# A change to a kernel

A Trainium2 kernel in raw Bass. Each change is traced through the code before it is run; then its result is given, and at the end why.

## The inputs

From the reference program:

~~~python
D_MODEL = 1024
BATCH = 1
SEQ = 256
DEPTH = 2
GRID_W = 64
CTX_LEN = 256
EPS = 1e-6
N_MOD = 9
DN_HEADS = 4
DN_HEAD_DIM = 128
DN_WIDTH = DN_HEADS * DN_HEAD_DIM
CONV_WIDTH = 3
DN_CHUNK = 64
DIFF_HEADS = 4
DIFF_QK_DIM = 64
DIFF_V_DIM = 2 * DIFF_QK_DIM
DIFF_WIDTH = DIFF_HEADS * DIFF_V_DIM
Q_BLOCK = 128
ROPE_BASE = 10000.0
RET_HEADS = 8
RET_KEY_DIM = D_MODEL // RET_HEADS
RET_VALUE_DIM = 2 * RET_KEY_DIM
RET_V_WIDTH = RET_HEADS * RET_VALUE_DIM
RET_CHUNK = 64
D_FF = 2816
N_AB_LAYERS = (DEPTH + 1) // 2
N_RET_LAYERS = DEPTH // 2
AB_SIZES = [DN_WIDTH] * 4 + [2 * DN_HEADS] * 2 + [DIFF_WIDTH] * 3
AB_IN = sum(AB_SIZES)
RET_SIZES = [RET_HEADS * RET_KEY_DIM] * 2 + [RET_V_WIDTH] * 2
RET_IN = sum(RET_SIZES)
kernel_name = "hybrid_deltanet_diffattn_retention_macaron_dit"
F32 = jnp.float32
~~~

The reference program's inputs, by name, type and shape:

~~~text
x: float32 [1, 256, 1024]
c: float32 [1, 1024]
ctx: float32 [1, 256, 1024]
c_ctx: float32 [1024]
ada_w: float32 [2, 1024, 9216]
ada_b: float32 [2, 9216]
norm_w: float32 [2, 3, 1024]
final_norm_w: float32 [1024]
ffn_w_in: float32 [2, 2, 1024, 5632]
ffn_w_out: float32 [2, 2, 2816, 1024]
ab_w_in: float32 [1, 1024, 3600]
ab_conv_w: float32 [1, 3, 1536]
dn_A_log: float32 [1, 2, 4]
dn_dt_bias: float32 [1, 2, 4]
dn_norm_w: float32 [1, 128]
diff_lambda: float32 [1, 4, 64]
diff_subln_w: float32 [1, 128]
ab_w_out: float32 [1, 1024, 1024]
ret_w_in: float32 [1, 1024, 6144]
ret_decay_logit: float32 [1, 2, 8]
ret_w_out: float32 [1, 2048, 1024]
~~~

## The kernel

This version passes the check below. Parts that the changes do not touch are left out, as marked.

~~~python
import math
import numpy as np
import concourse.bass as bass
from concourse import mybir
F32 = mybir.dt.float32
F32R = mybir.dt.float32r
BF16 = mybir.dt.bfloat16
ALU = mybir.AluOpType
ACT = mybir.ActivationFunctionType
AX = mybir.AxisListType
P = 128
D = 1024
KD = D // P
SEQ = 256
T = 2 * SEQ
NT = T // P
FF = 2816
NF = FF // P
FA, FB = 12, 10
# ... lines 20 to 23 left out
CTX, LAT = slice(0, SEQ), slice(SEQ, T)
NEG = -1.0e30
LEVELS = 7
C_ID, C_ONE, C_TRIF, C_TRIB, C_CUTF, C_CUTB = range(6)
# ... lines 28 to 37 left out
    tok = np.arange(SEQ)
# ... lines 39 to 58 left out
class Tally:
    def __init__(self, sem):
        self.sem, self.n, self.i, self.k = sem, 0, 0, 0
    def inc(self, instruction, by=1):
        instruction.then_inc(self.sem, by)
        self.n += by
    def now(self):
        return self.n + self.i * self.k
    def enter(self, i, k):
        self.i, self.k, self.at = i, k, self.n
    def wait_by(self, eng):
        eng.wait_ge(self.sem, self.now())
    def leave(self, rounds):
        assert self.n - self.at == self.k, (self.n, self.at, self.k)
        self.n = self.at + rounds * self.k
        self.i = self.k = 0
def stages(names):
    return {name: n + 1 for n, name in enumerate(names)}
def build(nc, a):
    sems = {}
    def sem(name):
        if name not in sems:
            sems[name] = nc.alloc_semaphore(name)
        return sems[name]
# ... lines 83 to 85 left out
    def put(name, shape, dt=F32, at=None):
        size = int(np.prod(shape[1:])) * (2 if dt == BF16 else 4)
        if at is None:
            at = cursor[0]
            cursor[0] += (size + 31) // 32 * 32
            assert cursor[0] <= end, (name, cursor[0], end)
        return nc.alloc_sbuf_tensor_at(name, shape, dt, offset=at), at
    x, _ = put("x", [P, KD, T])
    h_parts, at_h = put("h_parts", [P, 2, KD, T], F32R)
    h_lo, h_hi = h_parts[:, 0], h_parts[:, 1]
    first_squares, _ = put("first_squares", [P, KD, T], at=at_h)
    w_raw = [put(f"w_raw{i}", [P, 2048])[0] for i in range(2)]
    w_hi, w_lo = [None, None], [None, None]
    w_hi[0], at_ring = put("w_hi0", [P, 2048], F32R)
    w_lo[0], _ = put("w_lo0", [P, 2048], F32R)
    w_hi[1], _ = put("w_hi1", [P, 2048], F32R)
    w_lo[1], _ = put("w_lo1", [P, 2048], F32R)
    ada_w, at_ada = put("ada_w", [P, 2, D])
    silu_c, _ = put("silu_c", [P, 2, D])
    ada_product, _ = put("ada_product", [P, D], BF16)
    at_r = cursor[0]
    cursor[0] += 72 * 1024
    sil, at_sil = put("sil", [P, 2, T])
    prod, at_prod = put("prod", [P, 2, T])
    const, _ = put("const", [P, NCONST])
    mcol, _ = put("mcol", [P, 2, NADA])
    mbias, _ = put("mbias", [P, NADA])
    norm_g, _ = put("norm_g", [P, 7, KD])
    mod, _ = put("mod", [P, 6, 3, 2, KD])
    mod_tmp, _ = put("mod_tmp", [P, 2, KD])
    conv_w, _ = put("conv_w", [P, 12, 3])
    vecs, _ = put("vecs", [P, 8])
    gate_in, _ = put("gate_in", [P, 2, 32])
    small, _ = put("small", [P, 512])
    hid_parts, _ = put("hid_parts", [P, 2, FA, T], F32R, at=at_r)
    hid_lo, hid_hi = hid_parts[:, 0], hid_parts[:, 1]
    ada00, _ = put("ada00", [P, KD, 2, D], at=at_r)
    w_hi.append(put("w_hi2", [P, 2048], F32R, at=at_r + 56 * 1024)[0])
    w_lo.append(put("w_lo2", [P, 2048], F32R, at=at_r + 48 * 1024)[0])
    idle_tile, _ = put("idle_tile", [P, T], BF16, at=at_r + 64 * 1024)
    one_column, _ = put("one_column", [P, 1], at=at_r + 65 * 1024)
    c_cols = small[:, 440:440 + 2 * KD]
    KB = 1024
    dn, _ = put("dn", [P, 4, DNH, T], at=at_r)
    df, _ = put("df", [P, 2 * DFH, T], at=at_r + 32 * KB)
    df_v, _ = put("df_v", [P, NT, DFH, P], at=at_r + 56 * KB)
    df_o, _ = put("df_o", [P, NT, DFH, P], at=at_r + 64 * KB)
    k_tok, _ = put("k_tok", [P, NT, DNH, P], at=at_r + 32 * KB)
    v_tok, _ = put("v_tok", [P, NT, DNH, P], at=at_r + 40 * KB)
    k_sq, _ = put("k_sq", [P, NT, DNH, P], at=at_r + 48 * KB)
    q_sq, _ = put("q_sq", [P, DNH, T], at=at_r + 16 * KB)
# ... lines 137 to 139 left out
    for c in range(2):
        s0 = spots[10 * c:10 * c + 10]
# ... lines 142 to 155 left out
    levels, _ = put("levels", [P, LEVELS * P], at=at_ring + 28 * KB)
    g_rest, g_exps = (small[:, n:n + 64].rearrange("p (w n) -> p w n", w=2) for n in (160, 224))
    dn_o, _ = put("dn_o", [P, NT, DNH, P], at=at_r + 16 * KB)
    y_dn, _ = put("y_dn", [P, DNH, T], at=at_r)
    o_sq, _ = put("o_sq", [P, NT * DNH, P], at=at_r + 8 * KB)
    df_sq, _ = put("df_sq", [P, NT * DFH, P], at=at_r)
    y_df, _ = put("y_df", [P, DFH, T], at=at_h + 24 * KB)
    rq, _ = put("rq", [P, RH, SEQ], at=at_r)
    rk, _ = put("rk", [P, RH, T], at=at_r + 8 * KB)
    rv, _ = put("rv", [P, NT, 2 * D], at=at_r + 24 * KB)
    rg, _ = put("rg", [P, RH, 2, 256], at=at_r + 56 * KB)
    ry_span, _ = put("ry_span", [P, 4, 16, SEQ], F32R, at=at_r + 8 * KB)
    ry_parts = ry_span[:, 0:4:3]
    ry_lo, ry_hi = ry_span[:, 0], ry_span[:, 3]
    rc, _ = put("rc", [P, 8 * SEQ], at=at_ada)
    r_decay = [put(f"r_decay{i}", [P, 6 * P], at=(at_ada + 8 * KB, at_h)[i])[0] for i in range(2)]
# ... lines 172 to 177 stand in the diff
        return const[:, i * P:(i + 1) * P]
    ident, ones = c_(C_ID), c_(C_ONE)
    def over(ap, n):
        return ap.unsqueeze(1).to_broadcast([P, n, ap.shape[1]])
    def spread(ap, n):
        return ap.unsqueeze(2).to_broadcast([P, ap.shape[1], n])
    runs = []
# ... lines 185 to 199 stand in the diff
    run("diff", 6, 2048, tiles("w_ab", 0))
    run("ab", 1, D, lambda r: a["w_ab16"])
    run("conv", 6, 2048, tiles("w_ab", 6))
# ... lines 203 to 205 left out
    ffn_runs(2)
    run("retg", 8, 2048, tiles("w_ret_t", 0))
    run("retq", 4, 2048, tiles("w_ret", 0))
# ... lines 209 to 215 stand in the diff
    def walk(eng, name, body, tallies=(), skip=0, unrolled=False):
        _, s0, n, _, _ = R[name]
        looped = 0 if unrolled else (n - 2 - skip) // 2
        for r in range(skip):
            body(s0 + r, (s0 + r) % 2, r, ELEMS[s0 + r + 2])
        if looped >= 2:
            with eng.Fori(0, looped) as i:
                for t, k in tallies:
                    t.enter(i, k)
                for b in range(2):
                    r = skip + 2 * i + b
                    body(s0 + r, (s0 + skip + b) % 2, r, ELEMS[s0 + skip + b])
                for t, k in tallies:
                    t.leave(looped)
            first = skip + 2 * looped
        else:
            first = skip
        for r in range(first, n):
            s = s0 + r
            body(s, s % 2, r, ELEMS[s + 2] if s + 2 < STEPS else 0)
    raw_ready = [sem(f"raw_ready{i}") for i in range(2)]
    hi_ready = sem("hi_ready")
    lo_ready = sem("lo_ready")
    step_done = sem("step_done")
    acc_free = sem("acc_free")
# ... lines 241 to 243 left out
    hidden_lo = sem("hidden_lo")
# ... lines 245 to 247 left out
    root_done = sem("root_done")
    inverse_done = sem("inverse_done")
    rstd_done = sem("rstd_done")
# ... lines 251 to 256 left out
    ada_dot = sem("ada_dot")
    loaded = sem("loaded")
    c_silu = sem("c_silu")
# ... lines 260 to 266 stand in the diff
    for n in norms[1:]:
        squares_before[n] = count
        count += TAIL if n in SEAMS else KD
    seam_made, seam_placed, seam_squared = sem("seam_made"), sem("seam_placed"), sem("seam_squared")
    seam_summed, seam_rooted, seam_inverse, seam_spread = (sem(f"seam_{n}") for n in ("summed", "rooted", "inverse", "spread"))
# ... lines 272 to 278 left out
    ups_before = {}
    count = 0
    for j in range(4):
        for part, nf in (("a", FA), ("b", FB)):
# ... lines 283 to 285 left out
    ADA_START = 2 * KD
# ... lines 287 to 289 left out
    ada00_ready = [sem(f"ada00_ready{k}") for k in range(KD)]
    idle_set, even_squared, odd_squared = sem("idle_set"), sem("even_squared"), sem("odd_squared")
    pair_summed = sem("pair_summed")
# ... lines 293 to 298 stand in the diff
        def scale_and_shift(k):
            sp.dma_start(first_weights(k), a["ada00"][k]).then_inc(ada00_ready[k], 16)
        sp.dma_start(c_cols, a["c_cols"]).then_inc(c_cols_loaded, 16)
        for i in range(KD // 2):
            sp.dma_start(x[:, 2 * i:2 * i + 2], a["xT"][:, 2 * i:2 * i + 2]).then_inc(x_loaded[i], 16)
        weights(0)
        scale_and_shift(0)
        sp.dma_start(silu_c[:, 0, :], a["c_ctx"].partition_broadcast(P)).then_inc(c_loaded, 16)
        sp.dma_start(silu_c[:, 1, :], a["c"][0, :].partition_broadcast(P)).then_inc(c_loaded, 16)
# ... lines 308 to 311 left out
        for name, s0, n, elems, source in runs:
            def load(s, slot, r):
                sp.wait_ge(lo_ready, s - 1)
                src = source(r)
                sp.dma_start(w_raw[slot][:, 0:elems], src).then_inc(raw_ready[slot], 16)
            first = 2 if s0 == 0 else 0
            m = (n - first) // 2
            if m >= 2:
                with sp.Fori(0, m) as i:
                    for b in range(2):
                        load(s0 + first + 2 * i + b, (s0 + first + b) % 2, first + 2 * i + b)
# ... lines 323 to 333 stand in the diff
            if wait:
                pool.wait_ge(ada_dot, 2 * t - 2)
            index = t - ADA_START
# ... lines 337 to 339 left out
        for dst, key in ((conv_w[:], "conv_w"), (vecs[:, 0:1], "dn_norm"), (vecs[:, 1:2], "subln")):
            pool.dma_start(dst, a[key]).then_inc(loaded, 16)
        pool.dma_start(const[:, 2 * P:], a["const"][:, 2 * P:]).then_inc(loaded, 16)
        pool.dma_start(gate_in[:, 0, :], a["a_log"][0, :].partition_broadcast(P)).then_inc(loaded, 16)
        pool.dma_start(gate_in[:, 1, :], a["dt_bias"][0, :].partition_broadcast(P)).then_inc(loaded, 16)
        pool.dma_start(small[:, 0:16], a["ret_decay"][0, :].partition_broadcast(P)).then_inc(loaded, 16)
        pool.dma_start(small[:, 64:320], a["lam"][0, :].partition_broadcast(P)).then_inc(loaded, 16)
# ... lines 347 to 356 left out
        pool_retention(pool)
    S_U3, S_RO = R["up3a"][1], R["retout"][1]
    for n, at in enumerate((24, 40)):
# ... lines 360 to 367 stand in the diff
        if freed is not None:
            act.wait_ge(step_done, freed)
        elif not (isinstance(s, int) and s < 3):
            act.wait_ge(step_done, s - 1)
        act.activation(w_hi[parts_of(s, slot)][:, 0:elems], w_raw[slot][:, 0:elems], ACT.Copy).then_inc(hi_ready, 1)
    def act_up(act, name, cols):
        n = cols.stop - cols.start
        u0 = ups_before[name] - ups_before["up3a"]
        def body(s, slot, r, ahead):
            act.wait_ge(step_done, s + 1)
            if cols == LAT:
                act.activation(sil[:, slot, :].rearrange("p (u t) -> p u t", u=2), ps[:, 2 * slot:2 * slot + 2, CTX],
                               ACT.Copy).then_inc(lat_copied, 1)
            else:
# ... lines 382 to 399 stand in the diff
        return 0 if norm == "n00" else KD // 2 + whole.index(norm) - 1
    def act_square(act, norm, r, slot, cols):
        n = cols.stop - cols.start
# ... lines 403 to 405 left out
        act.activation(out, x[:, bass.ds(r, 1), cols].rearrange("p a n -> p (a n)"),
                       ACT.Square).then_inc(sq_ready, 1)
    warm_root, _ = put("warm_root", [P, 1])
    warmed = sem("warmed")
    SEAM = (NRM, NRM + 1)
    def act_down_norm(act, name, norm, cols):
        s0 = R[name][1]
        def body(s, slot, r, ahead):
            if norm in SEAMS and isinstance(r, int) and r >= TAIL:
                if r == TAIL:
                    act_seam(act, norm, s0 + TAIL)
                return
            if isinstance(r, int) and r == KD - 1:
                act.activation(warm_root[:], vecs[:, 2:3], ACT.Sqrt).then_inc(warmed, 1)
            if ahead and norm == "n12" and isinstance(r, int) and r >= KD - 2:
                split_hi(act, s + 2, slot, ahead, freed=S_RO)
            elif ahead:
                split_hi(act, s + 2, slot, ahead)
            act.wait_ge(acc_free, s + 3)
            act_square(act, norm, r, slot, cols)
        walk(act, name, body, skip=2)
    def scaled_part(c, cols):
        return (prod[:, 0, cols], prod[:, 1, cols], sil[:, 1, cols], sil[:, 0, cols])[c % 4]
    def act_seam(act, norm, s6):
# ... lines 430 to 437 left out
        def root(half):
            t = token_tiles(SEAMS[norm][half])
            act.wait_ge(seam_summed, done + half + 1)
            act.activation(norm_columns(norm, 0, 0)[:, t.start:t.stop], ps[:, SEAM[half], t.start:t.stop], ACT.Sqrt,
                           bias=vecs[:, 2:3], scale=1.0 / D).then_inc(seam_rooted, 1)
# ... lines 443 to 464 left out
        cols = SEAMS[norm][half]
# ... lines 466 to 468 left out
    def act_root(act, norm, t0, scale):
        k = norms.index(norm)
        act.wait_ge(ssq_done, sums_before(norm) + (KD // 2 if norm == "n00" else 1))
        act.activation(norm_columns(norm, t0, 0), ps[:, NRM, t0:NT], ACT.Sqrt, bias=vecs[:, 2:3],
                       scale=scale).then_inc(root_done, 1)
    def act_modulate(act, norm):
        k, base_c = norms.index(norm), chunks_before[norm]
        def one(c, b):
            act.wait_ge(normed, base_c + c + 1)
            if norm == "n00":
# ... lines 479 to 483 left out
                act.activation(mod[:, 0, 1, :, c], mcol[:, :, c] if c else ps[:, 5, 2:4], ACT.Identity,
                               bias=mbias[:, c:c + 1]).then_inc(first_mod, 1)
# ... lines 486 to 488 left out
            for st, cols in live(norm):
                last = act.activation(sil[:, b, cols], prod[:, b, cols], ACT.Identity,
                                      bias=mod[:, k, 1, st, bass.ds(c, 1)], scale=mod[:, k, 0, st, bass.ds(c, 1)])
# ... lines 492 to 506 left out
        for c in range(KD):
            act.wait_ge(normed, base_c + c + 1)
            act.activation(h_hi[:, c, LAT], scaled_part(c, LAT), ACT.Identity,
                           bias=mod[:, k, 1, 1, c:c + 1]).then_inc(h_hi_done, 1)
# ... lines 511 to 515 left out
        return ((1, LAT),) if norm in ("n12", "fin") else ((0, CTX), (1, LAT))
    ALL = slice(0, T)
    def scalar_program(act):
        act.dma_start(const[:, 0:2 * P], a["const"][:, 0:2 * P]).then_inc(const_loaded, 16)
        act.dma_start(mbias[:], a["mbias"]).then_inc(mod_loaded, 16)
        act.dma_start(norm_g[:], a["norm_g"]).then_inc(mod_loaded, 16)
        act.wait_ge(sem("eps_set"), 1)
        act.activation(warm_root[:], vecs[:, 2:3], ACT.Sqrt).then_inc(warmed, 1)
        for r in range(0, KD, 2):
            act.wait_ge(x_loaded[r // 2], 16)
            act.activation(first_squares[:, r], x[:, r], ACT.Square).then_inc(even_squared, 1)
# ... lines 527 to 544 left out
        act_up(act, "up2a", ALL)
        act_plain(act, "down2a")
        act_up(act, "up2b", ALL)
        act_down_norm(act, "down2b", "n11", ALL)
# ... lines 549 to 560 stand in the diff
        dve.tensor_tensor(w_lo[parts_of(s, slot)][:, 0:elems], w_raw[slot][:, 0:elems],
                          w_hi[parts_of(s, slot)][:, 0:elems].bitcast(F32), ALU.subtract).then_inc(lo_ready, 1)
    def ada_tile(dve, t, slot):
        dve.wait_ge(ada_ready[slot], 8 * (t - ADA_START - slot) + 16)
# ... lines 565 to 570 left out
    def dve_up(dve, name, cols, ada):
        u0, t0 = ups_before[name], ada_next[0]
        n = cols.stop - cols.start
        def body(s, slot, r, ahead):
            if cols == LAT:
                dve.wait_ge(lat_copied, u0 - ups_before["up3a"] + r + 1)
                parts = sil[:, slot, :].rearrange("p (u t) -> p u t", u=2)
                dve.tensor_tensor(parts, ps[:, 2 * slot:2 * slot + 2, LAT], parts, ALU.add).then_inc(acc_free, 1)
# ... lines 579 to 581 left out
                dve.wait_ge(hidden_lo, u0 + r - 1)
                dve.tensor_tensor(prod[:, slot, 0:n], sil[:, slot, 0:n], sil[:, slot, n:2 * n], ALU.mult) \
                   .then_inc(lat_product, 1)
            else:
                dve.wait_ge(silu_done, u0 + r + 1)
                if not (isinstance(r, int) and u0 + r < 2):
                    dve.wait_ge(hidden_lo, u0 + r - 1)
                dve.tensor_tensor(prod[:, slot, 0:n], sil[:, slot, 0:n], ps[:, 2 * slot + 1, cols], ALU.mult) \
                   .then_inc(acc_free, 1)
# ... lines 591 to 593 left out
            dve.tensor_tensor(hid_lo[:, bass.ds(r, 1), cols].rearrange("p a n -> p (a n)"), prod[:, slot, 0:n],
                              hid_hi[:, bass.ds(r, 1), cols].rearrange("p a n -> p (a n)").bitcast(F32),
                              ALU.subtract).then_inc(hidden_lo, 1)
            for q in range(ada):
                ada_tile(dve, t0 + ada * r + q, (t0 + q) % 2)
        walk(dve, name, body, skip=2)
        ada_next[0] += ada * R[name][2]
    def dve_down(dve, name, norm_gate, streams, ada, norm=None):
        k, t0 = norms.index(norm_gate), ada_next[0]
        total = streams[-1][1].stop - streams[0][1].start
        def body(s, slot, r, ahead):
            if norm and not (isinstance(r, int) and (r < 2 or norm in SEAMS and r > TAIL)):
                dve.wait_ge(sq_ready, squares_before[norm] + r)
                dve.wait_ge(sq_added, adds_before(norm) + r - 2)
                dve.tensor_tensor(sil[:, 0, 0:total], sil[:, 0, 0:total], prod[:, 1 - slot, 0:total], ALU.add) \
                   .then_inc(sq_added, 1)
            if not (norm in SEAMS and isinstance(r, int) and r >= TAIL):
                dve.wait_ge(step_done, s + 1)
            if norm in SEAMS and isinstance(r, int) and r >= TAIL:
                if r == TAIL:
                    dve_seam(dve, norm, k, s)
                return
            parts = streams if streams is BOTH else ((1, CTX), (1, LAT))
            for n, (st, cols) in enumerate(parts):
                xc = x[:, bass.ds(r, 1), cols if streams is BOTH else LAT].rearrange("p a n -> p (a n)")
                if n and streams is not BOTH:
                    order_v.inc(last)
                    order_v.wait_by(dve)
                last = dve.scalar_tensor_tensor(out=xc, in0=ps[:, 2 * slot, cols],
                                                scalar=mod[:, k, 2, st, bass.ds(r, 1)], in1=xc,
                                                op0=ALU.mult, op1=ALU.add)
            last.then_inc(acc_free, 1)
            if ahead:
                split_lo(dve, s + 2, slot, ahead)
            if ada:
                ada_tile(dve, t0 + r, (t0 + slot + R[name][1]) % 2)
        walk(dve, name, body, skip=2 if norm else 0, tallies=() if streams is BOTH else ((order_v, 2),))
        ada_next[0] += R[name][2] if ada else 0
# ... lines 632 to 644 left out
        def inverse(half):
            t = token_tiles(SEAMS[norm][half])
            dve.wait_ge(seam_rooted, done + half + 1)
            dve.reciprocal(norm_columns(norm, 0, 8)[:, t.start:t.stop], norm_columns(norm, 0, 0)[:, t.start:t.stop]) \
               .then_inc(seam_inverse, 1)
        def scale(half, c):
            dve_seam_scale(dve, norm, half, c, s6)
# ... lines 652 to 685 left out
        cols = SEAMS[norm][half]
# ... lines 687 to 698 left out
        cols = SEAMS[norm][half]
# ... lines 700 to 712 left out
        order_v.inc(dve.scalar_tensor_tensor(out=mod[:, k, 0], in0=mod_tmp[:], scalar=1.0,
                                             in1=over(norm_g[:, k, :], 2), op0=ALU.add, op1=ALU.mult))
        dve.tensor_tensor(mod[:, k, 1], mcol[:, :, t:t + KD], bias(0), ALU.add).then_inc(mod_ready, 1)
        order_v.wait_by(dve)
    def dve_gate(dve, norm):
        k = norms.index(norm)
        t = 3 * KD * k + 2 * KD
        dve.wait_ge(ada_dot, 2 * (t + KD))
        order_v.inc(dve.tensor_tensor(mod_tmp[:], mcol[:, :, t:t + KD], over(mbias[:, t:t + KD], 2), ALU.add))
        order_v.wait_by(dve)
        order_v.inc(dve.tensor_scalar(mod[:, k, 2], mod_tmp[:], 1.0 if k % 3 == 1 else 0.5, None, ALU.mult))
        order_v.wait_by(dve)
    def norm_columns(norm, t0, at):
        first = 320 + 16 * norms.index(norm) + at
        return small[:, first + t0:first + NT]
    def dve_inverse(dve, norm, t0):
        dve.wait_ge(root_done, whole.index(norm) + 1)
        dve.reciprocal(norm_columns(norm, t0, 8), norm_columns(norm, t0, 0)).then_inc(inverse_done, 1)
    def dve_modulate(dve, norm):
        base_c, cols = chunks_before[norm], streams_of(norm)
# ... lines 733 to 753 left out
    ONLY = ((1, LAT),)
    def vector_program(dve):
        dve.memset(vecs[:, 2:3], EPS).then_inc(sem("eps_set"), 1)
        dve.memset(vecs[:, 3:4], 0.0).then_inc(sq_added, 1)
        for slot in range(2):
# ... lines 759 to 806 left out
        dve.memset(vecs[:, 6:7], 0.0).then_inc(ada_dot, 2 * ADA_START)
# ... lines 808 to 829 left out
        dve_up(dve, "up2b", ALL, 0)
        dve_mod(dve, "n11")
        dve_down(dve, "down2b", "n10", BOTH, 0, norm="n11")
# ... lines 833 to 853 stand in the diff
            lo = w_lo[slot][:, off + k * P:off + (k + 1) * P]
            pe.matmul(out, lo, rhs_hi(k), start=first and k == 0, stop=False)
            pe.matmul(out, hi, rhs_lo(k), start=False, stop=False)
            mm = pe.matmul(out, hi, rhs_hi(k), start=False, stop=last and k == nk - 1)
        return mm
    def pe_ready(pe, s):
        pe.wait_ge(lo_ready, s + 1)
        pe.wait_ge(acc_free, s + 1)
    def joint_products(pe, out, slot, off, parts, start, stop):
        pe.matmul(out, w_hi[slot][:, off:off + P], parts, start=start, stop=stop, skip_group_check=True)
        return pe.matmul(out[:, LAT], w_lo[slot][:, off:off + P], parts[:, 1], start=False, stop=stop,
# ... lines 865 to 871 stand in the diff
                if cols == LAT:
                    mm = joint_products(pe, ps[:, 2 * slot + u, :], slot, u * D + k * P, h_parts[:, :, k, LAT],
                                        k == 0, k == KD - 1)
# ... lines 875 to 884 left out
        mm.then_inc(step_done, 1)
    def pe_last_pairs(pe):
        for n in range(KD + 1):
            for i, k in ((0, n + 1), (1, n)) if n else ((0, 0), (0, 1), (1, 0)):
# ... lines 889 to 892 left out
                pe.wait_ge(h_lo_done, chunks_before["n12"] + k + 1)
# ... lines 894 to 896 left out
                if k == KD - 1:
                    mm.then_inc(step_done, 1)
    def pe_pairs(pe, name, cols, norm=None):
        def body(s, slot, r, ahead):
            if norm in SEAMS and isinstance(r, int) and r < 2:
                if r == 0:
                    pe_seam_pairs(pe, name, norm, s - 2)
                return
# ... lines 905 to 917 stand in the diff
                           start=r == 0 and t == t0, stop=r == KD - 1, skip_group_check=True)
        return mm
    def pe_seam_sum(pe, norm, half, s6, part):
        cols, bank = SEAMS[norm][half], SEAM[half]
        if part == 0:
            pe.wait_ge(sq_added, adds_before(norm) + TAIL - 1)
        pe.wait_ge(seam_squared, 4 * seam_before[norm] + 2 * half + part + 1)
# ... lines 925 to 931 left out
    def pe_seam_spread(pe, norm, half):
        cols, inverse = SEAMS[norm][half], norm_columns(norm, 0, 8)
# ... lines 934 to 938 left out
    def pe_seam_pairs(pe, name, norm, s6):
        s0 = R[name][1]
        for half, cols in enumerate(SEAMS[norm]):
# ... lines 942 to 956 left out
        for _ in range(n):
            pe.matmul(ps[:, 7, :], idle_tile[:, 0:P], idle_tile[:], start=True, stop=True)
    def pe_first_pairs(pe):
        def narrow(n, w):
            for k in range(KD):
                mm = pe.matmul(ps[:, 5 + n % 2, 2 * w:2 * w + 2], first_weights(n)[:, w, k * P:(k + 1) * P],
                               c_cols[:, 2 * k:2 * k + 2], start=k == 0 and w == 0, stop=k == KD - 1,
                               skip_group_check=True)
            return mm
        def scale(n):
            pe.wait_ge(ada00_ready[n], 16)
            if n >= 2:
                pe.wait_ge(first_mod, n - 1)
            narrow(n, 0).then_inc(scale_made, 1)
# ... lines 971 to 1004 left out
    def pe_down(pe, name, nk, parts, cols, norm=None, up=None, t0=0, ready=None, joined=0, begun=None):
        s0 = R[name][1]
        def half_chunk(i, half, between=lambda k: None):
            slot, cols = (s0 + TAIL + i) % 2, SEAMS[norm][half]
            for k in range(nk):
                lo, hi = (parts(k)[:, n, cols] for n in range(2))
# ... lines 1011 to 1017 left out
        def tail(pe):
# ... lines 1019 to 1023 left out
            def first(k):
# ... lines 1025 to 1029 left out
        def first_two(s):
            for k, i in [(k, i) for k in range(joined) for i in range(2)] + \
# ... lines 1032 to 1039 left out
                if k == nk - 1:
                    mm.then_inc(step_done, 1)
        def body(s, slot, r, ahead):
# ... lines 1043 to 1055 left out
            if up and isinstance(r, int) and r == 0:
                pe.wait_ge(hidden_lo, up - 1)
            for k in range(nk):
                if up and isinstance(r, int) and r == 0 and k == nk - 1:
                    pe.wait_ge(hidden_lo, up)
# ... lines 1061 to 1067 left out
                lo, hi = parts(k)[:, 0], parts(k)[:, 1]
                pe.matmul(ps[:, 2 * slot, cols], wlo, hi, start=k == 0, stop=False)
                pe.matmul(ps[:, 2 * slot, cols], whi, lo, start=False, stop=False)
                mm = pe.matmul(ps[:, 2 * slot, cols], whi, hi, start=False, stop=k == nk - 1)
            mm.then_inc(step_done, 1)
        walk(pe, name, body, skip=2)
# ... lines 1074 to 1079 stand in the diff
        pe.wait_ge(inverse_done, whole.index(norm) + 1)
        inverse = norm_columns(norm, 0, 8)
        for t in range(t0, NT):
# ... lines 1083 to 1088 stand in the diff
            pe_pairs(pe, name, cols, norm=of if part == "a" else None)
            pe_down(pe, f"down{j}{part}", nf, lambda k: hid_parts[:, :, k, cols], cols,
                    norm=norm if part == "b" else None, up=ups_before[name] + nf, t0=t0)
    def tensor_program(pe):
# ... lines 1093 to 1115 left out
        pe_ffn(pe, 1, ALL, "n02", "n10", 0)
        pe_ffn(pe, 2, ALL, "n10", "n11", 0)
        pe_ret(pe)
# ... lines 1119 to 1126 stand in the diff
    ab_turned, ab_placed = sem("ab_turned"), sem("ab_placed")
    gates, _ = put("gates", [P, 12, 32])
    ab_tok, G_Y, G_ABS, G_EXP, G_S, G_S2, G_POLY, G_OUT = (gates[:, n, :] for n in range(8))
    log_decay, beta, g_tmp = gates[:, 8, :], gates[:, 9, :], gates[:, 10, :]
    ab_raw, _ = put("ab_raw", [P, NT, 16])
# ... lines 1132 to 1135 left out
    attn_s, _ = put("attn_s", [P, 6])
    attn_n, _ = put("attn_n", [P, 4, 8])
# ... lines 1138 to 1161 left out
        order_v.inc(dve.scalar_tensor_tensor(out=p, in0=p, scalar=1.0, in1=s, op0=ALU.add, op1=ALU.mult))
        order_v.inc(dve.tensor_scalar(ab, y, 0.0, None, ALU.max))
        order_v.wait_by(dve)
        order_v.inc(dve.scalar_tensor_tensor(out=out, in0=p, scalar=2.0, in1=ab, op0=ALU.mult, op1=ALU.add))
# ... lines 1166 to 1177 left out
    def pe_diff_values(pe, s, slot, half):
        pe.wait_ge(lo_ready, s + 1)
        for t in range(NT):
            for kc in range(KD // 2):
                k = KD // 2 * half + kc
                hi, lo = (w[slot][:, kc * 512:(kc + 1) * 512] for w in (w_hi, w_lo))
                tokens = slice(t * P, (t + 1) * P)
# ... lines 1185 to 1343 left out
        act.activation(k_root, k_sum, ACT.Sqrt, bias=vecs[:, 2:3]).then_inc(k_rooted, 1)
# ... lines 1345 to 2000 left out
    def dve_ab(dve):
        def body(s, slot, r, ahead):
# ... lines 2003 to 2022 left out
    tables_ready, decays_ready = sem("tables_ready"), sem("decays_ready")
    lg, _ = put("lg", [P, 32])
    rs, _ = put("rs", [P, 2, 6])
    r_exps, r_decayed = sem("ret_exps"), sem("ret_decayed")
    r_scores, r_weighed, r_mixed = sem("ret_scores"), sem("ret_weighed"), sem("ret_mixed")
    r_squared, r_rooted, r_inverse, r_scaled = (sem(f"ret_{n}") for n in ("squared", "rooted", "inverse", "scaled"))
    r_turned, r_hi, r_lo = (sem(f"ret_{n}") for n in ("turned", "hi", "lo"))
# ... lines 2030 to 2033 left out
    def head_slots(eng, body, first=0):
# ... lines 2035 to 2038 left out
    S_RG, S_RV = R["retg"][1], R["retv"][1]
    COS_R, SIN_R = rc[:, 6 * SEQ:7 * SEQ], rc[:, 7 * SEQ:8 * SEQ]
    def windows(decay):
        return bass.AP(tensor=decay.tensor, offset=decay.offset, ap=[decay.ap[0], [P, 2], [1, SEQ]])
# ... lines 2043 to 2048 stand in the diff
        first = 2 * ((S_RV + t // 2) % 2)
        return first + t % 2 if r // 2 % 2 == 0 else 4 + t
    def token_products(pe, out, slot, r, kc, tokens):
        k = KD // 2 * (r % 2) + kc
        hi, lo = (w[slot][:, kc * 512:(kc + 1) * 512] for w in (w_hi, w_lo))
# ... lines 2054 to 2056 left out
    def retout_products(pe, i, first, last):
        slot = (S_RO + i) % 2
# ... lines 2059 to 2063 left out
        if last == 16:
            mm.then_inc(step_done, 1)
    def retout_two(pe):
        for part in ((0, 12, 14), (1, 0, 3), (0, 14, 16), (1, 3, 16)):
            retout_products(pe, *part)
    def pe_ret(pe):
        def gate_body(s, slot, r, ahead):
            pe.wait_ge(lo_ready, s + 1)
            if r == 0:
                pe.wait_ge(acc_free, s + 1)
            elif r % 2 == 0:
                pe.wait_ge(acc_free, s)
# ... lines 2076 to 2109 left out
        def body(h, b, has):
# ... lines 2111 to 2220 left out
    def dve_ret(dve):
# ... lines 2222 to 2268 left out
        def body(h, b, has):
# ... lines 2270 to 2280 left out
            if has(1):
# ... lines 2282 to 2288 left out
                for part in range(2):
                    last = dve.scalar_tensor_tensor(out=r_probs[1 - b][:, 512 * part:512 * (part + 1)]
# ... lines 2291 to 2317 left out
def lay_out(x, c, ctx, c_ctx, ada_w, ada_b, norm_w, final_norm_w, ffn_w_in, ffn_w_out, ab_w_in, ab_conv_w,
# ... lines 2319 to 2328 left out
    tokens = np.concatenate([ctx[0], x[0]], axis=0)
# ... lines 2330 to 2333 left out
    return {
# ... lines 2335 to 2337 left out
        "ada00": np.stack([columns(ada_w[0, :, D:2 * D], KD),
                           np.concatenate([columns(ada_w[0, :, 0:D], KD)[:1],
                                           ada_w[0, :, 0:D].T.reshape(KD, P, D)[1:]])], axis=2),
        "c_cols": np.stack([c_ctx.reshape(KD, P), c.reshape(KD, P)], axis=-1).transpose(1, 0, 2).reshape(P, 2 * KD),
# ... lines 2342 to 2348 stand in the diff
        "w_ret": pairs(ret_w_in[0][:, 0:2 * D], 16),
        "w_ret_t": np.concatenate([in_tokens(ret_w_in[0][:, 4 * D:6 * D]), in_tokens(ret_w_in[0][:, 2 * D:4 * D])]),
        "w_ret_out": columns(ret_w_out[0], KD),
# ... lines 2352 to 2357 left out
def kernel(**inputs):
    from concourse import bacc
    from concourse.bass_utils import run_bass_kernel_spmd
    arrays = {k: np.ascontiguousarray(v) for k, v in lay_out(**{k: np.asarray(v) for k, v in inputs.items()}).items()}
    nc = bacc.Bacc("TRN2", target_bir_lowering=False, num_devices=1)
# ... lines 2363 to 2370 stand in the diff
~~~

## The check

Each version is built for the chip and then run in the instruction-level simulator with its race detector on. The run must end, and the outputs must be finite and agree with the reference within bounds. A version can fail by a data race, a semaphore race, a deadlock, NaN or inf, wrong values, a read of memory that it has not written, or a refusal by the build. The simulator fills memory that was never written with NaN and refuses most reads of bytes that still belong to an earlier tile.

## Change 1, to the kernel above

~~~diff
--- before.py
+++ after.py
@@ -172,6 +172,11 @@
     r_back = [put(f"r_back{i}", [P, 6 * P], at=(at_ada + 11 * KB, at_h + 4 * KB)[i])[0] for i in range(2)]
     r_probs = [put(f"r_probs{i}", [P, 4 * SEQ], at=(at_sil, at_h + 20 * KB)[i])[0] for i in range(2)]
     r_square, _ = put("r_square", [P, 2 * SEQ], at=at_h + 28 * KB)
+    x_rows, _ = put("x_rows", [P, 2, D], at=at_ada)
+    gate_row, _ = put("gate_row", [P, D], at=at_ada + 8 * KB)
+    fin_row, _ = put("fin_row", [P, D], at=at_ada + 14 * KB)
+    y_row, _ = put("y_row", [P, 512], at=at_h)
+    fin_stat = small[:, 64:80]
     ps = nc.alloc_psum_tensor("ps", [P, 8, 512], F32)
     NRM = 4
     def c_(i):
@@ -185,15 +190,15 @@
     def run(name, n, elems, source):
         s0 = sum(r[2] for r in runs)
         runs.append((name, s0, n, elems, source))
-    def ffn_runs(j):
+    def ffn_runs(j, downs=None):
         def up(f0):
             return lambda r: a["w_up"][j, bass.ds(f0 + r, 1)].rearrange("a p n -> (a p) n")
         def down(f0, nf):
             return lambda r: a["w_down"][j, bass.ds(r, 1), :, f0 * P:(f0 + nf) * P].rearrange("a p n -> (a p) n")
-        run(f"up{j}a", FA, 2048, up(0))
-        run(f"down{j}a", KD, FA * P, down(0, FA))
-        run(f"up{j}b", FB, 2048, up(FA))
-        run(f"down{j}b", KD, FB * P, down(FA, FB))
+        downs = downs or [("a", KD, FA * P, down(0, FA)), ("b", KD, FB * P, down(FA, FB))]
+        for (part, n, elems, source), f0, nf in zip(downs, (0, FA), (FA, FB)):
+            run(f"up{j}{part}", nf, 2048, up(f0))
+            run(f"down{j}{part}", n, elems, source)
     def tiles(key, t0):
         return lambda r: a[key][bass.ds(t0 + r, 1)].rearrange("a p n -> (a p) n")
     ffn_runs(0)
@@ -209,7 +214,9 @@
     run("retk", 4, 2048, tiles("w_ret", 4))
     run("retv", 8, 2048, tiles("w_ret_t", 8))
     run("retout", KD, 2048, tiles("w_ret_out", 0))
-    ffn_runs(3)
+    def down_rows(r0):
+        return lambda r: a["w_down_rows"][bass.ds(r0 + r, 1)].rearrange("a p n -> (a p) n")
+    ffn_runs(3, [("a", FA // 2, 2048, down_rows(0)), ("b", FB // 2, 2048, down_rows(FA // 2))])
     R = {r[0]: r for r in runs}
     STEPS = sum(r[2] for r in runs)
     ELEMS = [r[3] for r in runs for _ in range(r[2])]
@@ -260,7 +267,7 @@
     norms = ["n00", "n01", "n02", "n10", "n11", "n12", "fin"]
     TAIL = KD - 2
     SEAMS = {"n01": (CTX, LAT), "n02": (CTX, LAT), "n10": (CTX, LAT), "n11": (LAT, CTX)}
-    whole = [n for n in norms if n not in SEAMS]
+    whole = [n for n in norms if n not in SEAMS and n != "fin"]
     chunks_before = {n: KD * i for i, n in enumerate(whole)}
     seam_before = {n: i for i, n in enumerate(SEAMS)}
     squares_before, count = {"n00": 0}, 0
@@ -293,6 +300,12 @@
     def first_weights(k):
         return ada00[:, KD - 1 - k]
     scale_made, first_dot, first_mod = sem("scale_made"), sem("first_dot"), sem("first_mod")
+    S_D3, S_U3B, S_END = R["down3a"][1], R["up3b"][1], R["down3b"][1] + FB // 2
+    rows_turned, rows_copied, piece_done, piece_added = (sem(n) for n in ("rows_turned", "rows_copied", "piece_done", "piece_added"))
+    means_made, row_weighed, rows_scaled = (sem(n) for n in ("means_made", "row_weighed", "rows_scaled"))
+    PIECES = ((0, 0, 512), (0, 512, 1024), (1, 0, 512), (1, 512, 1024))
+    def evictions(s):
+        return s + 1 - (FA // 2 if isinstance(s, int) and s >= S_U3B else 0)
     def sp_program(sp):
         def weights(k):
             sp.dma_start(w_raw[k][:, 0:ELEMS[k]], runs[0][4](k)).then_inc(raw_ready[k], 16)
@@ -323,11 +336,10 @@
                 first += 2 * m
             for r in range(first, n):
                 load(s0 + r, (s0 + r) % 2, r)
-        for half in range(2):
-            chunks = slice(half * KD // 2, (half + 1) * KD // 2)
-            sp.wait_ge(sem("out_ready"), half + 1)
-            sp.dma_start(a["out"][:, chunks], x[:, chunks, LAT]).then_inc(sem("out_stored"), 16)
-        sp.wait_ge(sem("out_stored"), 32)
+        for tok, cols in ((0, slice(0, D)), (1, slice(D // 2, D))):
+            sp.wait_ge(rows_scaled, tok + 1)
+            sp.dma_start(a["out"][tok, :, cols], x_rows[:, tok, cols]).then_inc(sem("out_stored"), 16)
+        sp.wait_ge(sem("out_stored"), 48)
     ADA_BEFORE_DN = ADA_START + 60 + 2
     def pool_program(pool):
         def tile(t, slot, wait=True):
@@ -360,8 +372,8 @@
         w_hi.append(put(f"w_hi{3 + n}", [P, 2048], F32R, at=at_r + at * KB)[0])
         w_lo.append(put(f"w_lo{3 + n}", [P, 2048], F32R, at=at_r + (at + 8) * KB)[0])
     def parts_of(s, slot):
-        if isinstance(s, int) and s in (2, S_U3, S_U3 + 1):
-            return 2 if s == 2 else 3 + s - S_U3
+        if isinstance(s, int) and s in (2, S_U3, S_U3 + 1, S_END - 1):
+            return 3 + s - S_U3 if s in (S_U3, S_U3 + 1) else 2
         return slot
     def split_hi(act, s, slot, elems, freed=None):
         act.wait_ge(raw_ready[slot], 8 * (s - slot) + 16)
@@ -382,18 +394,55 @@
                 act.activation(sil[:, slot, 0:n], ps[:, 2 * slot, cols], ACT.Silu).then_inc(silu_done, 1)
             if ahead and not (isinstance(s, int) and s in (0, S_U3)):
                 split_hi(act, s + 2, slot, ahead)
-            act.wait_ge(acc_free, s + 3)
+            act.wait_ge(acc_free, evictions(s) + 2)
             if cols == LAT:
                 act.activation(sil[:, slot, 0:n], sil[:, slot, 0:n], ACT.Silu).then_inc(silu_done, 1)
                 act.wait_ge(lat_product, u0 + r + 1)
             act.activation(hid_hi[:, bass.ds(r, 1), cols].rearrange("p a n -> p (a n)"), prod[:, slot, 0:n],
                            ACT.Copy).then_inc(hidden_hi, 1)
+            if name == "up3a" and 2 <= r <= 5:
+                act_copy_rows(act, r - 1)
         walk(act, name, body, unrolled=cols == LAT, skip=2 if name == "up0a" else 0)
+    def act_copy_rows(act, n):
+        if n < 3:
+            bank, first, last = ((7, 0, 512), (6, 512, 768), (4, 768, 1024))[n]
+            act.wait_ge(rows_turned, (3, 3, 6)[n])
+            dst = x_rows[:, 1, 0:512] if n == 0 else x_rows[:, :, first:last]
+            src = ps[:, bank, :] if n == 0 else ps[:, bank, :].rearrange("p (t f) -> p t f", t=2)
+        else:
+            half = n - 3
+            act.wait_ge(rows_turned, 4 + half)
+            dst, src = gate_row[:, 512 * half:512 * (half + 1)], ps[:, 5 + 2 * half, :]
+        act.activation(dst, src, ACT.Copy).then_inc(rows_copied, 1)
     def act_plain(act, name):
         def body(s, slot, r, ahead):
             if ahead:
                 split_hi(act, s + 2, slot, ahead)
         walk(act, name, body)
+    def act_down_rows(act):
+        split_hi(act, S_END - 3, (S_END - 3) % 2, 2048)
+        split_hi(act, S_END - 2, (S_END - 2) % 2, 2048)
+        split_hi(act, S_END - 1, (S_END - 1) % 2, 2048, freed=S_D3)
+        act.activation(warm_root[:], vecs[:, 2:3], ACT.Sqrt).then_inc(warmed, 1)
+        means, order = 0, Tally(means_made)
+        for n, (tok, first, last) in enumerate(PIECES):
+            act.wait_ge(piece_added, n + 1)
+            order.inc(act.activation(sil[:, n % 2, 0:last - first], x_rows[:, tok, first:last], ACT.Square,
+                                     accum_out=fin_stat[:, n:n + 1]))
+            order.wait_by(act)
+            bias = fin_stat[:, 4 + means:5 + means] if first else vecs[:, 2:3]
+            if last == D:
+                act.activation(fin_stat[:, 8 + tok:9 + tok], fin_stat[:, n:n + 1], ACT.Sqrt, bias=bias,
+                               scale=1.0 / D).then_inc(root_done, 1)
+            else:
+                means += 1
+                order.inc(act.activation(fin_stat[:, 4 + means:5 + means], fin_stat[:, n:n + 1], ACT.Identity,
+                                         bias=bias, scale=1.0 / D))
+        act.wait_ge(row_weighed, 1)
+        act.wait_ge(inverse_done, len(whole) + 2)
+        order.inc(act.activation(x_rows[:, 1, 0:512], y_row[:], ACT.Copy, scale=fin_stat[:, 11:12]))
+        order.wait_by(act)
+        act.dma_start(a["out"][1, :, 0:512], x_rows[:, 1, 0:512]).then_inc(sem("out_stored"), 16)
     def adds_before(norm):
         return 1 + sum(TAIL - 1 if n in SEAMS else KD - 2 for n in norms[1:norms.index(norm)])
     def sums_before(norm):
@@ -549,12 +598,12 @@
         act_ret(act)
         act_down_norm(act, "retout", "n12", LAT)
         act_root(act, "n12", 2, 1.0 / D)
+        act_copy_rows(act, 0)
         act_modulate(act, "n12")
         act_up(act, "up3a", LAT)
         act_plain(act, "down3a")
         act_up(act, "up3b", LAT)
-        act_down_norm(act, "down3b", "fin", LAT)
-        act_root(act, "fin", 2, 1.0 / D)
+        act_down_rows(act)
     order_v = Tally(sem("vector_order"))
     def split_lo(dve, s, slot, elems):
         dve.wait_ge(hi_ready, s + 1)
@@ -833,21 +882,49 @@
         dve_ret(dve)
         dve_gate(dve, "n11")
         dve_mod(dve, "n12")
+        dve_gate(dve, "n12")
         dve_down(dve, "retout", "n11", ONLY, 0, norm="n12")
+        dve.wait_ge(rows_turned, 1)
+        dve.tensor_copy(x_rows[:, 0, 0:512], ps[:, 5, :])
         dve_inverse(dve, "n12", 2)
         dve_modulate(dve, "n12")
-        dve_gate(dve, "n12")
         dve_up(dve, "up3a", LAT, 0)
-        dve_down(dve, "down3a", "n12", ONLY, 0)
+        for q in range(FA // 2):
+            split_lo(dve, S_D3 + q + 2, (S_D3 + q) % 2, 2048)
         dve_up(dve, "up3b", LAT, 0)
-        dve_down(dve, "down3b", "n12", ONLY, 0, norm="fin")
-        dve_inverse(dve, "fin", 2)
-        dve.wait_ge(rstd_done, len(whole))
-        for c in range(KD):
-            last = dve.scalar_tensor_tensor(out=x[:, c, LAT], in0=x[:, c, LAT], scalar=norm_g[:, 6, c:c + 1],
-                                            in1=ps[:, NRM, LAT], op0=ALU.mult, op1=ALU.mult)
-            if c % (KD // 2) == KD // 2 - 1:
-                last.then_inc(sem("out_ready"), 1)
+        for q in range(FB // 2 - 2):
+            split_lo(dve, S_END - 3 + q, (S_END - 3 + q) % 2, 2048)
+        dve_pieces(dve)
+    def dve_pieces(dve):
+        def piece(n):
+            tok, first, last = PIECES[n]
+            tmp = prod[:, n % 2, 0:last - first]
+            dve.wait_ge(piece_done, n + 1)
+            order_v.inc(dve.tensor_tensor(tmp, ps[:, 4 + 2 * tok + first // 512, first % 512:first % 512 + last - first],
+                                          gate_row[:, first:last], ALU.mult))
+            order_v.wait_by(dve)
+            dve.tensor_tensor(x_rows[:, tok, first:last], x_rows[:, tok, first:last], tmp, ALU.add) \
+               .then_inc(piece_added, 1)
+        def inverse(tok):
+            dve.wait_ge(root_done, len(whole) + tok + 1)
+            dve.reciprocal(fin_stat[:, 10 + tok:11 + tok], fin_stat[:, 8 + tok:9 + tok]).then_inc(inverse_done, 1)
+        def scale(tok, half):
+            cols = slice(512 * half, 512 * (half + 1))
+            dve.wait_ge(inverse_done, len(whole) + tok + 1)
+            return dve.scalar_tensor_tensor(out=x_rows[:, tok, cols], in0=x_rows[:, tok, cols],
+                                            scalar=fin_stat[:, 10 + tok:11 + tok], in1=fin_row[:, cols],
+                                            op0=ALU.mult, op1=ALU.mult)
+        dve.wait_ge(rows_copied, 5)
+        piece(0)
+        piece(1)
+        dve.wait_ge(tables_ready, 32)
+        inverse(0)
+        scale(0, 0)
+        for n in range(2, 4):
+            piece(n)
+        scale(0, 1).then_inc(rows_scaled, 1)
+        inverse(1)
+        scale(1, 1).then_inc(rows_scaled, 1)
     def products(pe, out, slot, off, nk, rhs_hi, rhs_lo, first=True, last=True):
         for k in range(nk):
             hi = w_hi[slot][:, off + k * P:off + (k + 1) * P]
@@ -865,7 +942,7 @@
                          skip_group_check=True)
     def pair_products(pe, s, slot, cols, norm=None, freed=None):
         pe.wait_ge(lo_ready, s + 1)
-        pe.wait_ge(acc_free, s + 1 if freed is None else freed)
+        pe.wait_ge(acc_free, evictions(s) if freed is None else freed)
         for k in range(KD if norm else 0):
             pe.wait_ge(h_lo_done, chunks_before[norm] + k + 1)
             for u in range(2):
@@ -905,13 +982,14 @@
             if norm == "n12" and isinstance(r, int) and r < 2:
                 if r == 0:
                     pe_last_pairs(pe)
+                    pe_turn_rows(pe, 4, ((0, 6), (0, 7), (1, 6), (1, 7)))
                 return
             if norm == "n00" and isinstance(r, int) and r < 2:
                 if r == 0:
                     pe_first_pairs(pe)
                 return
             pair_products(pe, s, slot, cols, norm if isinstance(r, int) and r == 0 else None)
-        walk(pe, name, body, skip=4 if norm == "n00" else 2)
+        walk(pe, name, body, skip=4 if norm == "n00" else 2, unrolled=name == "up3b")
     def pe_ssq(pe, norm, r, squares, t0):
         for t in range(t0, NT):
             mm = pe.matmul(ps[:, NRM, t:t + 1], squares[:, (t - t0) * P:(t - t0 + 1) * P], ones[:, 0:1],
@@ -1074,6 +1152,10 @@
         if norm and norm not in SEAMS:
             pe.wait_ge(sq_added, adds_before(norm) + KD - 2)
             pe_ssq(pe, norm, 0, sil[:, 0], t0)
+            if norm == "n12":
+                pe_turn_rows(pe, 5, [(0, c) for c in range(4)])
+                pe_turn_rows(pe, 6, ((0, 4), (0, 5), (1, 4), (1, 5)))
+                pe_turn_rows(pe, 7, [(1, c) for c in range(4)])
             pe.wait_ge(sq_ready, squares_before[norm] + KD)
             pe_ssq(pe, norm, KD - 1, prod[:, (s0 + KD - 1) % 2], t0).then_inc(ssq_done, 1)
     def pe_rstd(pe, norm, t0):
@@ -1083,6 +1165,58 @@
             mm = pe.matmul(ps[:, NRM, t * P:(t + 1) * P], inverse[:, t:t + 1].to_broadcast([P, P]), ident,
                            start=True, stop=True)
         mm.then_inc(rstd_done, 1)
+    def pe_turn_rows(pe, bank, tiles):
+        for n, (tok, c) in enumerate(tiles):
+            mm = pe.transpose(ps[:, bank, n * P:(n + 1) * P], x[:, c, SEQ + tok * P:SEQ + (tok + 1) * P], ident)
+        mm.then_inc(rows_turned, 1)
+    def pe_spread_gate(pe):
+        for half in range(2):
+            if half == 0:
+                pe.wait_ge(inverse_done, whole.index("n12") + 1)
+            else:
+                pe.wait_ge(rows_copied, 1)
+            for c in range(4):
+                column = mod[:, norms.index("n12"), 2, 1, 4 * half + c:4 * half + c + 1]
+                mm = pe.matmul(ps[:, 5 + 2 * half, c * P:(c + 1) * P], column.to_broadcast([P, P]), ident,
+                               start=True, stop=True)
+            mm.then_inc(rows_turned, 1)
+    def row_products(pe, s, k, tok, first, last, start, stop):
+        slot, kh = parts_of(s, s % 2), 2 * (s - S_D3 if s < S_U3B else s - R["down3b"][1]) + k
+        tokens = slice(SEQ + tok * P, SEQ + (tok + 1) * P)
+        out = ps[:, 4 + 2 * tok + first // 512, first % 512:first % 512 + last - first]
+        hi, lo = (w[slot][:, k * D + first:k * D + last] for w in (w_hi, w_lo))
+        pe.matmul(out, hid_hi[:, kh, tokens], lo, start=start, stop=False, skip_group_check=True)
+        pe.matmul(out, hid_lo[:, kh, tokens], hi, start=False, stop=False, skip_group_check=True)
+        return pe.matmul(out, hid_hi[:, kh, tokens], hi, start=False, stop=stop, skip_group_check=True)
+    def pe_down_rows(pe, part):
+        name = f"down3{part}"
+        _, s0, n, _, _ = R[name]
+        if part == "a":
+            pe.wait_ge(rows_copied, 5)
+        for r in range(n if part == "a" else n - 2):
+            pe.wait_ge(lo_ready, s0 + r + 1)
+            pe.wait_ge(hidden_lo, ups_before[f"up3{part}"] + 2 * r + 2)
+            for k in range(2):
+                for tok in range(2):
+                    for half in range(2):
+                        mm = row_products(pe, s0 + r, k, tok, 512 * half, 512 * (half + 1),
+                                          part == "a" and r == 0 and k == 0, False)
+            mm.then_inc(step_done, 1)
+        if part == "a":
+            return
+        pe.wait_ge(hidden_lo, ups_before["up3b"] + FB)
+        for n, (tok, first, last) in enumerate(PIECES):
+            for s in range(S_END - 2, S_END):
+                if n == 0:
+                    pe.wait_ge(lo_ready, s + 1)
+                for k in range(2):
+                    mm = row_products(pe, s, k, tok, first, last, False, s == S_END - 1 and k == 1)
+            mm.then_inc(piece_done, 1)
+    def pe_ffn_last(pe):
+        pe_pairs(pe, "up3a", LAT, norm="n12")
+        pe_down_rows(pe, "a")
+        pe_pairs(pe, "up3b", LAT)
+        pe_down_rows(pe, "b")
     def pe_ffn(pe, j, cols, of, norm, t0):
         for part, nf in (("a", FA), ("b", FB)):
             name = f"up{j}{part}"
@@ -1119,8 +1253,8 @@
         pe_down(pe, "retout", 16, lambda k: ry_parts[:, :, k, :], LAT, norm="n12", t0=2,
                 begun=retout_two)
         pe_rstd(pe, "n12", 2)
-        pe_ffn(pe, 3, LAT, "n12", "fin", 2)
-        pe_rstd(pe, "fin", 2)
+        pe_spread_gate(pe)
+        pe_ffn_last(pe)
     dnf = dn[:].rearrange("p a h t -> p (a h) t")
     S_AB = R["ab"][1]
     S_Z_END = R["about"][1]
@@ -2043,6 +2177,11 @@
     def pool_retention(pool):
         pool.wait_ge(ada_dot, 2 * NADA)
         pool.dma_start(rc[:], a["ret_tables"]).then_inc(tables_ready, 16)
+        pool.wait_ge(tables_ready, 16)
+        pool.dma_start(fin_row[:], a["fin_g"][0, :].partition_broadcast(P)).then_inc(tables_ready, 16)
+        pool.wait_ge(tables_ready, 32)
+        pool.wait_ge(piece_added, 3)
+        pool.tensor_tensor(y_row[:], x_rows[:, 1, 0:512], fin_row[:, 0:512], ALU.mult).then_inc(row_weighed, 1)
     def gate_bank(r):
         return 2 * ((S_RG + r // 2) % 2)
     def value_bank(r, t):
@@ -2342,7 +2481,9 @@
         "mbias": ada_b.reshape(NADA, P).T,
         "norm_g": np.concatenate([norm_w.reshape(6, D), final_norm_w[None]]).reshape(7, KD, P).transpose(2, 0, 1),
         "w_up": ffn_w_in.reshape(4, KD, P, 2, NF, P).transpose(0, 4, 2, 3, 1, 5).reshape(4, NF, P, 2 * D),
-        "w_down": ffn_w_out.reshape(4, NF, P, KD, P).transpose(0, 3, 2, 1, 4).reshape(4, KD, P, FF),
+        "w_down": ffn_w_out.reshape(4, FF, D)[:3].reshape(3, NF, P, KD, P).transpose(0, 3, 2, 1, 4).reshape(3, KD, P, FF),
+        "w_down_rows": ffn_w_out.reshape(4, FF, D)[3].reshape(NF // 2, 2, P, D).transpose(0, 2, 1, 3).reshape(NF // 2, P, 2 * D),
+        "fin_g": final_norm_w.reshape(1, D),
         "w_ab": np.concatenate([pairs(w_qk, 8), w_v, pairs(w[:, 0:2048], 16)]),
         "w_ab16": columns(np.pad(w[:, 2048:2064], ((0, 0), (0, P - 16)), mode="wrap"), 1)[0],
         "w_ab_out": columns(np.concatenate([ab_w_out[0][512:], ab_w_out[0][:512]]), KD),
@@ -2363,8 +2504,8 @@
     aps = {}
     for name, v in arrays.items():
         aps[name] = nc.dram_tensor(f"in_{name}", v.shape, mybir.dt.from_np(v.dtype), kind="ExternalInput").ap()
-    aps["out"] = nc.dram_tensor("out_y", (P, KD, SEQ), F32, kind="ExternalOutput").ap()
+    aps["out"] = nc.dram_tensor("out_y", (2, P, D), F32, kind="ExternalOutput").ap()
     build(nc, aps)
     r = run_bass_kernel_spmd(nc, [{f"in_{k}": v for k, v in arrays.items()}], core_ids=[0])
     got = r.results[0]["out_y"]
-    return got.transpose(2, 1, 0).reshape(1, SEQ, D)
+    return got.reshape(1, SEQ, D)
~~~

### Trace

1. Hunks in order.
 - New SBUF views: `x_rows` (at_ada, 8 KB), `gate_row` (at_ada+8 KB, 4 KB), `fin_row` (at_ada+14 KB, 4 KB), `y_row` (at_h, 2 KB), `fin_stat` (small 64:80).
 - `ffn_runs` takes `downs`; layer 3 has down3a with 6 steps and down3b with 5, 2048 elements each.
 - `whole` loses "fin". New semaphores, `PIECES`, `evictions`. SP stores rows.
 - `parts_of` sends S_END-1 to set 2. ACT gains `act_copy_rows` and `act_down_rows`.
 - DVE moves `dve_gate(n12)`, copies bank 5, and gains `dve_pieces`.
 - PE turns x into banks 4 to 7, spreads the gate, and runs `row_products`.
 - Pool loads `fin_row` and makes `y_row`. Host layouts and the output shape change.

2. Space. The ada region is 8+8+2 = 18 KB and `fin_row` ends at 18 KB. `r_back0` spans 11 to 14 KB, so `fin_row` overlaps only `silu_c` and `ada_product`. Pool issues its load after `ada_dot` reaches 2*NADA and `tables_ready` 16, when the ada work is finished. Nothing moves the cursor.

3. Can two increments meet a `tables_ready` wait? Pool waits 16 before issuing the second DMA, so 16 means the tables alone. DVE and Pool wait 32 for `fin_row`. Unambiguous.

4. Row turning. `rows_turned` on PE runs: bank 5 = 1, bank 6 = 2, bank 7 = 3 in retout's end; gate bank 5 = 4, gate bank 7 = 5; bank 4 = 6 after `pe_last_pairs`. The first three read x chunks 0 to 5 after `sq_added` has its sixth retout add. That add opens DVE's body r = 7, after x chunk 6 was updated. Chunks 6 and 7 wait for every `h_lo_done`, which needs the whole norm. Chunk readiness holds.

5. Is a bank overwritten while still read? Bank 5: DVE's `tensor_copy` precedes `dve_inverse`, and the gate spread waits `inverse_done` 2. Bank 7: the spread waits `rows_copied` 1, ACT's copy of bank 7. Bank 4: the rstd columns have been read once all `h_lo_done` are in. Banks 4 to 7 are next written in down3a, after `rows_copied` 5. ACT copies 1 to 4 fall in up3a at r = 2..5, waiting 3, 6, 4, 5, all issued earlier on PE. No collision and no cycle. Retention's last reads of banks 5 to 7 are in lines left out; its PSUM results feed the `ry_parts` that retout consumes.

6. Do `x_rows` and `gate_row` overwrite live retention data? They cover `rc`, `r_decay0` and part of `r_back0`. The writes wait on `rows_turned`, after retout products that depend on all heads, so retention's use of those tables is over.

7. Gate values: `dve_gate(n12)` now precedes retout on DVE, and PE sees `mod` through `inverse_done`. The broadcast column as stationary against `ident` gives out[m,n] = col[n], the wanted row. `mod_tmp` reuse after `dve_mod` is behind `order_v.wait_by`.

8. Accumulator counts. `acc_free` starts two ahead, so step s waits s+1. down3a evicts nothing for 6 steps. At up3b r = 0, `evictions` gives S_U3B+1-6 = S_D3+1, the count after up3a's r = 10 is evicted. Six is even, so that is the same slot. ACT waits two more, its own eviction. PE and ACT unroll up3b, so s is an int; DVE only increments. The last trip, r = 9, follows the same arithmetic.

9. Weight splits. DVE's down3a loop splits S_D3+2 to S_D3+7, ending on up3b's first two; `act_plain` covers the same six (four looped, two unrolled). up3b's r = 8, 9 split down3b's 0, 1. The last three are S_END-3, -2, -1 on both engines. S_END-3 waits `step_done` S_END-4, which is down3b r = 0 done; S_END-2 waits r = 1. PE increments after r = 0, 1, 2, so no hang arises.

10. Set 2 for S_END-1 lies at at_r+48..64 KB. `hid_parts` ends at 12*2*512*4 = 48 KB. `w_lo[4]` also starts at 48 KB, but its only use is S_U3+1, and `freed=S_D3` waits for all up3a steps. `row_products` uses the same `parts_of`.

11. Products. `w_down_rows[r,p,k,:]` is row (2r+k)*128+p; `kh` runs 0..11 in part a and 0..9 in part b with source offset 6, so chunk 12 meets up3b's first. Start is set only for r = 0, k = 0, once in each of the four banks; all later matmuls accumulate, and up3b stays in banks 0 to 3. Hidden rewrites in up3b wait `step_done` of an up3b step, which PE reaches after down3a, since matmuls complete in order as the Trainium skill's TensorE page states. Each piece writes 512 fp32, one full bank.

12. Norm statistics. After piece 0, `means` becomes 1 before the write, so column 5 is written and piece 1 reads column 5. Piece 2 writes column 6, and piece 3 reads 6. Hence sqrt(ss0/D + eps + ss1/D) lands in 8 and 9. Self-waits on `means_made` run 1, 3, 4, 6, each covering the prior mean. This honours the VectorE page's warning that a ScalarE accumulator output used as the next operand is stale without a semaphore.

13. Tail orders. `root_done` goes 2 to 3 and 4, and `inverse_done` likewise; with len(whole) = 2 the waits match. `scale(0,0)` overwrites a row ACT has squared, behind `root_done` 3. In `piece`, `order_v` separates the product from the add; tmp reuse in `prod` follows PE's `hidden_lo` wait. Can Pool's `y_row` clobber h? `piece_added` 3 follows `piece_done` 3, after all up3b reads. Pool touches SBUF only. ACT's last copy waits `row_weighed` and `inverse_done` 4, then its own completion before the DMA.

14. Does SP store incomplete rows? `rows_scaled` 1 sits on `scale(0,1)`, after `scale(0,0)` on the strict-FIFO DVE; its increment follows both. SP sends row block 0 and the second half of block 1, ACT the rest: 3*16 = 48. The output reshape matches tokens.

15. Operand rules: the transpose is fp32 throughout; each VectorE op has at most one PSUM input; ACT `Copy` with a column scale is an ordinary activation form. `small` 64:80 held lam values consumed layers earlier, though other uses of it in left-out lines cannot be seen.

16. No fault stands. The riskiest access is reusing banks 5 and 7 for the gate while copies read them, closed by `inverse_done` 2 and `rows_copied` 1. Next is `x_rows` over `rc`, closed by the `rows_turned` waits. The forecast is a pass, with leftover risk in unseen retention lines.

Verdict before the run: it passes the check (chance of passing: 80 in 100).

### Result

The version passed the check. It also gave the right result on a Trainium2 chip.

## Why change 1 passed

A near version failed with a data race:

~~~text
PsumBankConflict: PSUM bank conflict (core 0): DVE READ(ps) and the earlier PE WRITE(ps) both use PSUM bank 7, partitions 0-31, and nothing orders them: the earlier instruction is PE instruction #9362 and engine DVE is only synchronized with PE instructions through #9350.
Prior Instruction I-15536 :  PE Matmult out=[dt.float32@ps_set+3840:[[4096, 128], [1, 256]]] in=[dt.float32r@w_hi2_75_set+1792:[[2048, 128], [1, 256]], dt.float32r@hid_parts_73_set+11136:[[12288, 128], [1, 128]]] start_tensor_calc=False stop_tensor_calc=True tile_size=(128, 128) tile_position=(0, 0)  update:S[piece_done]++1
[cut]
~~~

From that version to this one:

~~~diff
--- before.py
+++ after.py
@@ -304,5 +304,5 @@
     rows_turned, rows_copied, piece_done, piece_added = (sem(n) for n in ("rows_turned", "rows_copied", "piece_done", "piece_added"))
     means_made, row_weighed, rows_scaled = (sem(n) for n in ("means_made", "row_weighed", "rows_scaled"))
-    PIECES = ((0, 0, 512), (0, 512, 1024), (1, 0, 512), (1, 512, 768), (1, 768, 1024))
+    PIECES = ((0, 0, 512), (0, 512, 1024), (1, 0, 512), (1, 512, 1024))
     def evictions(s):
         return s + 1 - (FA // 2 if isinstance(s, int) and s >= S_U3B else 0)
@@ -921,5 +921,5 @@
         inverse(0)
         scale(0, 0)
-        for n in range(2, 5):
+        for n in range(2, 4):
             piece(n)
         scale(0, 1).then_inc(rows_scaled, 1)
~~~

The tight place is the tail, where DVE reads a finished accumulator while PE is still multiplying. In `dve_pieces`, `piece(n)` waits only for `piece_done` n+1 and then reads bank `4 + 2 * tok + first // 512`. With `PIECES = ((0, 0, 512), (0, 512, 1024), (1, 0, 512), (1, 512, 1024))`, the four pieces take banks 4, 5, 6 and 7, one each. Whatever PE writes after the increment that frees piece n therefore lies in another bank.

The near version split the last piece into `(1, 512, 768), (1, 768, 1024)`, and both halves fall in bank 7. The message fits. The PE write at offset 3840 is 7*512 + 256, the second half of bank 7, and it updates `piece_done`. A piece is 2 steps x 2 `k` x 3 matmuls = 12 instructions, exactly the gap from #9350 to #9362, so DVE had synchronized through the fourth piece only. The DVE instruction is not printed; it is likely the `tensor_tensor` of `piece(3)`.

The deciding rule stands in the message and in the Trainium skill's PSUM page: two engines must be ordered by bank (and quadrant), disjoint columns notwithstanding.

The trace in hindsight. The deciding fact is in step 11, "Each piece writes 512 fp32, one full bank". It was not joined to DVE's reads in `dve_pieces`, which run while PE computes the next piece; step 5 closed bank reuse only up to down3a, and step 16 ranked the gate's reuse of banks 5 and 7 as riskiest. Recounted and right: `means_made` waits 1, 3, 4, 6 in the statistics (one more, at 7, guards ACT's last copy); `out_stored` 48; `hid_parts` 48 KB; `evictions` at up3b giving S_D3+1. Steps 5 and 15 rested partly on left-out lines, for retention's PSUM reads and other uses of `small` 64:80. The result settles those doubts for this run, with the chip's result also right.

To carry over. When an output is cut into pieces so that one engine drains a piece while TensorE computes the next, map each piece to its PSUM bank and check that a later piece never writes the bank being drained, even at disjoint columns.
